# Two transformer layers: latent attention, then differential attention

A Trainium2 kernel in Tile, and a series of changes to it. Each change is traced through the code, then its result is given.

The kernel runs a multi-head latent attention layer and a differential attention layer over 1024 rows of width 1024, with adaptive norms and gates. TensorE works on pairs of high and low parts, so most products are three matmuls (two in a few places), and PSUM is split into tags S, T and A with two buffers each. SBUF work tiles are 49 pages of one tag, "pg", and intermediate rows pass through DRAM tiles. Each layer's attention loop is a software pipeline over units of one head and one 128-row query tile: in one step the scores, maximum and exponential belong to later units than the transposes, the value product takes a pair of units, and side work such as output weights is hung on chosen steps. Tile dependencies follow the order in which the code writes and reads each tile, and a slot is freed once all accesses to its tile are done.

## The inputs

The reference program's inputs, by name, type and shape:

~~~text
x: float32 [1, 1024, 1024]
c: float32 [1, 1024]
positions: int32 [1, 1024]
ada_w: float32 [2, 1024, 3072]
ada_b: float32 [2, 3072]
norm_g: float32 [2, 1024]
mla_w_in: float32 [1, 1024, 1696]
mla_q_norm_g: float32 [1, 384]
mla_w_q_up: float32 [1, 384, 1536]
mla_kv_norm_g: float32 [1, 256]
mla_w_kv_up: float32 [1, 256, 2048]
mla_w_o: float32 [1, 1024, 1024]
diff_w_in: float32 [1, 1024, 4096]
diff_lq1: float32 [1, 64]
diff_lk1: float32 [1, 64]
diff_lq2: float32 [1, 64]
diff_lk2: float32 [1, 64]
diff_head_g: float32 [1, 128]
diff_w_o: float32 [1, 1024, 1024]
final_g: float32 [1024]
~~~

## The kernel

This version passes the check below. Parts that the changes do not touch are left out, as marked.

~~~python
import math
from contextlib import ExitStack
import concourse.bass as bass
import concourse.tile as tile
from concourse import mybir
from concourse.masks import make_identity
F32 = mybir.dt.float32
F32R = mybir.dt.float32r
I32 = mybir.dt.int32
AF = mybir.ActivationFunctionType
ALU = mybir.AluOpType
AX = mybir.AxisListType
PSUM = bass.MemoryType.PSUM
DRAM = bass.MemoryType.DRAM
P = 128
D = 1024
NT = D // P
EPS = 1e-6
NPAGES = 49
AHEAD = 2
QR, KVR, ROPE = 384, 256, 32
LAT = QR + KVR + ROPE
# ... lines 23 to 26 left out
LINIT = 0.8 - 0.6 * math.exp(-0.3)
INV_FREQ = [
# ... lines 29 to 36 left out
ROUND = 1.5 * 2.0 ** 23
# ... lines 38 to 46 left out
def body(tc, x, c, positions, ada_w, ada_b, norm_g, mla_w_in, mla_q_norm_g, mla_w_q_up,
# ... lines 48 to 51 left out
    with ctx:
        const = ctx.enter_context(tc.tile_pool(name="const", bufs=1))
        pgp = ctx.enter_context(tc.tile_pool(name="pages", bufs=NPAGES))
        col = ctx.enter_context(tc.tile_pool(name="col", bufs=1))
        psp = ctx.enter_context(tc.tile_pool(name="ps", bufs=2, space=PSUM))
        drp = ctx.enter_context(tc.tile_pool(name="dr", bufs=1, space=DRAM))
        ctx.enter_context(tc.manual_schedule(engines={mybir.EngineType.PE, mybir.EngineType.SP}))
        uid = [0]
        def nm(s):
            uid[0] += 1
            return f"{s}_{uid[0]}"
        def page(shape=(P, D), dt=F32, name="pg"):
            return pgp.tile(list(shape), dt, tag="pg", name=nm(name))
        def S_():
            return psp.tile([P, 2, 512], F32, tag="S", name=nm("S"))
        def T_():
            return psp.tile([P, 512], F32, tag="T", name=nm("T"))
        def A_():
            return psp.tile([P, 512], F32, tag="A", name=nm("A"))
        def cl(n, tag, bufs=2, dt=F32):
            return col.tile([P, n], dt, tag=tag, bufs=bufs, name=nm(tag))
        def cst(shape, name, dt=F32):
            return const.tile(list(shape), dt, name=name)
        V, A, G, T = nc.vector, nc.scalar, nc.gpsimd, nc.tensor
        f = lambda ap: ap.bitcast(F32)
        def hi(eng, o, i):
            if eng == "A":
                A.activation(o, i, AF.Copy)
            elif eng == "V":
                V.tensor_copy(o, i)
            else:
                G.tensor_scalar(o, i, 1.0, 1.0, op0=ALU.mult, op1=ALU.mult)
        def lo(eng, o, i, h):
            (V if eng == "V" else G).tensor_tensor(o, i, f(h), op=ALU.subtract)
        def rsqrt_steps(v, y, t):
# ... lines 87 to 97 left out
        def rsqrt(v, n):
            y, t = cl(n, f"rsy{n}"), cl(n, f"rst{n}")
            for _ in rsqrt_steps(v, y, t):
                pass
            return y
        def mm3(ps, pairs, lh, ll, rh, rl):
            n = len(pairs)
            for i, k in enumerate(pairs):
                T.matmul(ps, lh(k), rh(k), start=i == 0, stop=False)
                T.matmul(ps, lh(k), rl(k), start=False, stop=False)
                T.matmul(ps, ll(k), rh(k), start=False, stop=i == n - 1)
        class Rows:
            def __init__(self, name):
                self.name = name
                self.t = {}
            def alloc(self, hf, js=range(4)):
                for j in js:
                    for z in range(2):
                        self.t[z, hf, j] = page((P, 2, 512), F32R, self.name)
            def half(self, z, k, hf):
                return self.t[z, hf, k // 2][:, k % 2, :]
            def tile(self, z, k, st):
                return self.half(z, k, st // 4)[:, (st % 4) * P:(st % 4 + 1) * P]
# ... lines 121 to 125 left out
        MAN = {mybir.EngineType.Activation, mybir.EngineType.DVE, mybir.EngineType.Pool}
# ... lines 127 to 134 left out
        def small_loads():
            R = lambda ap: ap.rearrange("(k p) -> k p", p=P)
# ... lines 137 to 143 left out
        def small_columns():
# ... lines 145 to 161 left out
            V.tensor_copy(posT, tp[:, 0:24])
        def norm_rows(src, e):
            norm_scale(src, row_sums(src), e)
        def row_sums(src):
            ss = cl(4, "ss")
            for j in range(4):
                A.activation(junk, src[j], AF.Square, accum_out=ss[:, j:j + 1])
            return ss
        def norm_scale(src, ss, e):
            ms = cl(4, "ms")
            V.tensor_scalar(ms, ss, 1.0 / D, EPS, op0=ALU.mult, op1=ALU.add)
            r = rsqrt(ms, 4)
            for j in range(4):
                (V if e[j % len(e)] == "V" else G).tensor_scalar(src[j], src[j], r[:, j:j + 1], 1.0, op0=ALU.mult, op1=ALU.mult)
        def transpose4(xn, kt, ps=T_):
            tp = ps()
            for j in range(4):
                T.transpose(tp[:, j * P:(j + 1) * P], xn[j][:, kt * P:(kt + 1) * P], ident)
            return tp
        def ada_acc(layer, part):
            def load(k):
                w = page(name="adaw")
                nc.sync.dma_start(w, ada_w[layer, k * P:(k + 1) * P, part * D:(part + 1) * D])
                return w
            ws = []
            for k in range(8 + AHEAD):
# ... lines 188 to 195 left out
                yield acc if k >= 0 else 1
        def ada_red(acc, red, part):
            for j in range(2):
                tp = T_()
                for i in range(4):
                    T.transpose(tp[:, i * P:(i + 1) * P], acc[:, (4 * j + i) * P:(4 * j + i + 1) * P], ident)
                V.tensor_reduce(red[:, part, 4 * j:4 * j + 4], tp.rearrange("p (a b) -> p a b", b=P),
                                axis=AX.X, op=ALU.add)
        def ada_cols(layer, accs):
            for part in range(2):
                for acc in ada_acc(layer, part):
                    yield
                accs.append(acc)
        def ada_cols_end(layer, accs, res):
            red = cst([P, 2, 8], f"ada{layer}")
            for part in range(2):
                ada_red(accs[part], red, part)
                yield
            b, a = red[:, 0, :], red[:, 1, :]
            V.tensor_tensor(red.rearrange("p a b -> p (a b)"), red.rearrange("p a b -> p (a b)"), ab[layer], op=ALU.add)
            V.scalar_tensor_tensor(a, a, 1.0, ng[layer], op0=ALU.add, op1=ALU.mult)
            res += [a, b]
        def ada_gate(layer):
            for acc in ada_acc(layer, 2):
                yield
            g = page(name="gate")
            nc.sync.dma_start(g[0:1, :], ada_b[layer:layer + 1, 2 * D:3 * D])
            yield
            V.tensor_tensor(acc[0:1, :], acc[0:1, :], g[0:1, :], op=ALU.add)
            yield
            for j in range(2):
                tp = A_()
                T.matmul(tp, ones, acc[:, j * 512:(j + 1) * 512], start=True, stop=True)
                A.activation(g[:, j * 512:(j + 1) * 512], tp, AF.Copy)
            yield
            nc.sync.dma_start(GD[layer], g)
        def row_load(src):
            t = page(name="row")
            nc.sync.dma_start(t, src)
            return t
        def wload(w, c0, n):
            kn = D // n
            raws = []
            for kk in range(8 // kn):
                raw = page((P, kn, n), name="wraw")
                nc.sync.dma_start(raw, w[kk * kn * P:(kk + 1) * kn * P, c0:c0 + n].rearrange("(j p) n -> p j n", p=P))
                raws.append(raw)
            return raws, kn
        def wsplit(raws, kn):
            tiles = []
            for raw in raws:
                shape = (P, kn, D // kn)
                h_, l_ = page(shape, F32R, "wh"), page(shape, F32R, "wl")
                hi("V", h_, raw)
                lo("P", l_, raw, h_)
                tiles.append((h_, l_))
            return (lambda k, s: tiles[k // kn][0][:, k % kn, s]), (lambda k, s: tiles[k // kn][1][:, k % kn, s])
        def silu_of(ps, o, n):
            e = page(name="sig")[:, 0:n]
            A.activation(e, ps, AF.Tanh, scale=0.5)
            V.tensor_scalar(e, e, 0.5, 0.5, op0=ALU.mult, op1=ALU.add)
            V.tensor_tensor(o, ps, e, op=ALU.mult)
        def wo_load(w, k):
            raw = page(name="woraw")
            nc.sync.dma_start(raw, w[k * P:(k + 1) * P, :])
            return raw
        def wo_split(raw, e):
            h_, l_ = page(dt=F32R, name="woh"), page(dt=F32R, name="wol")
            hi(e, h_, raw)
            lo("P", l_, raw, h_)
            return h_, l_
        def o_split(oT, og, hf, k):
            src = og[k][:, hf * 512:(hf + 1) * 512]
            hi("A", oT.half(0, k, hf), src)
            lo("V", oT.half(1, k, hf), src, oT.half(0, k, hf))
        def out_k(ps, st, oT, wo, k, ns=(0, 1)):
            for n in ns:
                cn = slice(n * 512, (n + 1) * 512)
                o = ps[n] if isinstance(ps, tuple) else ps[:, n]
                T.matmul(o, oT.tile(0, k, st), wo[k][0][:, cn], start=k == 0, stop=False)
                T.matmul(o, oT.tile(0, k, st), wo[k][1][:, cn], start=False, stop=False)
                T.matmul(o, oT.tile(1, k, st), wo[k][0][:, cn], start=False, stop=k == 7)
        def out_mm(ps, st, oT, wo, ks):
            for n in range(2):
                for k in ks:
                    out_k(ps, st, oT, wo, k, (n,))
        def project_out(st, oT, wo, gate, res, o, ps=None):
            if ps is None:
                ps = S_()
                out_mm(ps, st, oT, wo, range(8))
            if isinstance(ps, tuple):
                for n in range(2):
                    sl = slice(n * 512, (n + 1) * 512)
                    V.tensor_tensor(o[:, sl], ps[n], gate[:, sl], op=ALU.mult)
            else:
                V.tensor_tensor(o, ps.rearrange("p a b -> p (a b)"), gate, op=ALU.mult)
            G.tensor_tensor(o, o, res, op=ALU.add)
        def pump(g, n=1):
            for _ in range(n):
                if next(g, 0) == 0:
                    return
        NL = LAT // 2
        ab1, GD = [], drp.tile([2, P, D], F32, name="GD")
        wlp = []
        def wlat(k, n, z):
            u = (k * 2 + n) * 2 + z
            if u // 3 == len(wlp):
                wlp.append(page((P, 3, NL), F32R, "wlp"))
            return wlp[u // 3][:, u % 3, :]
        ab0 = cst([P, 2, 8], "ab0")
        hT = Rows("hT")
        acc3 = []
        half = lambda ps, n: (ps[n][:, 0:NL] if isinstance(ps, tuple) else ps[:, n, 0:NL])
        def lat_mm(ps, st, ks):
            for n in range(2):
                for k in ks:
                    o = half(ps, n)
                    T.matmul(o, hT.tile(0, k, st), wlat(k, n, 0), start=k == 0, stop=False)
                    T.matmul(o, hT.tile(0, k, st), wlat(k, n, 1), start=False, stop=False)
                    T.matmul(o, hT.tile(1, k, st), wlat(k, n, 0), start=False, stop=k == 7)
        def ada_load(c):
            ws = []
            for kk in range(2):
                for part in (0, 1):
                    w = page((P, 4, 256), name="adaw")
                    nc.sync.dma_start(w, ada_w[0, kk * 512:(kk + 1) * 512, part * D + c * 256:part * D + (c + 1) * 256]
                                      .rearrange("(j p) n -> p j n", p=P))
                    ws.append(w)
            return ws
        def wlat_load(c, ws):
            for kt in (2 * c, 2 * c + 1):
                w = page((P, 2, NL), name="wlat")
                nc.sync.dma_start(w.rearrange("p a b -> p (a b)"), mla_w_in[0, kt * P:(kt + 1) * P, 0:LAT])
                ws.append(w)
            return ws
        def ada_sums(c, ws):
            acc = accs[c] = page((P, 2, 256), name="acc")
            for k in range(8):
                for part in (0, 1):
                    w, a = ws[2 * (k // 4) + part][:, k % 4], acc[:, part]
                    if k == 0:
# ... lines 337 to 340 left out
        def lat_weights(c, ws):
            for kt in (2 * c, 2 * c + 1):
                w = ws[4 + kt - 2 * c]
                for n in range(2):
                    hi("A", wlat(kt, n, 0), w[:, n])
                    lo("P", wlat(kt, n, 1), w[:, n], wlat(kt, n, 0))
        def ada_turn(c):
            tp = T_()
            for i in range(4):
                T.transpose(tp[:, i * P:(i + 1) * P], accs[c][:, i // 2, (i % 2) * P:(i % 2 + 1) * P], ident)
            return tp
        def ada_columns(c, tp):
            cs = slice(2 * c, 2 * c + 2)
            V.tensor_reduce(ab0[:, :, cs], tp.rearrange("p (q a b) -> p q a b", q=2, b=P), axis=AX.X, op=ALU.add)
            V.tensor_tensor(ab0[:, :, cs], ab0[:, :, cs], ab[0].rearrange("p (a b) -> p a b", b=8)[:, :, cs], op=ALU.add)
            V.scalar_tensor_tensor(ab0[:, 1, cs], ab0[:, 1, cs], 1.0, ng[0][:, cs], op0=ALU.add, op1=ALU.mult)
# ... lines 357 to 368 left out
        def xload(st):
            t = page(name="x")
            nc.sync.dma_start(t, x[0, st * P:(st + 1) * P, :])
            xt.append(t)
# ... lines 373 to 488 left out
        OGD = drp.tile([8, P, D], F32, name="OGD")
        def gate_load(m):
            og[m] = page(name="og")
            nc.sync.dma_start(og[m], OGD[m])
# ... lines 493 to 521 left out
        RD = drp.tile([2, H0, ROPE, D], F32R, name="RD")
# ... lines 523 to 560 left out
        def rope_store(g, sl, rh, rl):
            for z, t in ((0, rh), (1, rl)):
                for X in range(2):
                    nc.sync.dma_start(f(RD[z, g * 8:(g + 1) * 8, X * 16:(X + 1) * 16, sl]), f(t[:, X, :]))
        Vt = {}
        Vw = {}
        def v_load(qd):
            raw = page((P, 2, 4, P), name="vraw")
            nc.sync.dma_start(raw.rearrange("p a b c -> p a (b c)"),
                              mla_w_kv_up[0, :, qd * 512:(qd + 1) * 512].rearrange("(j p) n -> p j n", p=P))
            return raw
        def v_split(raw):
            w = page((P, 2, 2, 256), F32R, "vw")
            for k in range(2):
                o = lambda z: w[:, z, k].rearrange("p (a b) -> p a b", b=64)
                hi("P", o(0), raw[:, k, :, 64:128])
                lo("P", o(1), raw[:, k, :, 64:128], o(0))
            return w
        def v_rows(qd, s2, psum=A_):
            w = Vw[qd]
            if s2 == 0:
# ... lines 582 to 607 left out
        def qk_split(raw, kraw):
# ... lines 609 to 614 left out
            return (lambda z, k: qw[:, z, k].rearrange("p a b -> p (a b)")), (lambda z, k: kw[:, z, k].rearrange("p a b -> p (a b)"))
        def q_half(pr, qw, hf, psum=A_):
            ps = psum()
            mm3(ps, range(3), lambda k: qw(0, k), lambda k: qw(1, k),
# ... lines 619 to 626 left out
            for i in range(2):
                q, src = Qt[2 * pr + i, hf], ps[i * 64:(i + 1) * 64, :]
                V.scalar_tensor_tensor(q[0:64, 1], src, SC0, f(q[0:64, 0]), op0=ALU.mult, op1=ALU.subtract)
        def k_half(pr, kw, hf, psum=A_):
            sl = slice(hf * 512, (hf + 1) * 512)
            ps = psum()
# ... lines 633 to 641 left out
        def transpose_unit(p, pth, ptl, j, n):
            tp = T_()
            for i in range(4):
                kt = 4 * n + i
                T.transpose(tp[:, i * P:(i + 1) * P], p[:, kt * P:(kt + 1) * P], ident)
            return tp
        def split_unit(tp, pth, ptl, j, n):
            src = tp.rearrange("p (a b) -> p a b", b=P)
            o = slice(j * P, (j + 1) * P)
            hi("A", pth[n][:, :, o], src)
            V.tensor_tensor(ptl[n][:, :, o], src, f(pth[n][:, :, o]), op=ALU.subtract)
        class Unit0:
            def __init__(self, u):
                self.h, self.qt = divmod(u, 8)
            def scores(self):
                q = Qt[self.h, self.qt // 4]
                b = self.h % 3
                sl = slice((self.qt % 4) * P, (self.qt % 4 + 1) * P)
                self.ps = S_()
                for n in range(2):
                    kn = slice(n * 512, (n + 1) * 512)
                    T.matmul(self.ps[:, n], q[:, 0, sl], Kh[b][:, kn], start=True, stop=False)
                    T.matmul(self.ps[:, n], q[:, 0, sl], Kl[b][:, kn], start=False, stop=False)
                    T.matmul(self.ps[:, n], q[:, 1, sl], Kh[b][:, kn], start=False, stop=True)
            def maximum(self):
                self.m = cl(1, "m", 4)
                V.tensor_reduce(self.m, self.ps, axis=AX.XY, op=ALU.max, negate=True)
            def softmax(self):
                l = cl(1, "l", 4)
                p = self.p = page(name="p")
                A.activation(p.rearrange("p (a b) -> p a b", b=512), self.ps, AF.Exp, bias=self.m, accum_out=l)
                V.reciprocal(l, l)
                G.tensor_scalar(p, p, l, 1.0, op0=ALU.mult, op1=ALU.mult)
        class Chunk:
            def __init__(self):
                self.h, self.l = [None] * 2, [None] * 2
            def transposes(self, unit):
                return [transpose_unit(unit.p, self.h, self.l, unit.qt % 2, n) for n in range(2)]
# ... lines 680 to 686 left out
        def pv0(h, ch):
            v = Vt[h]
            ps = A_()[:, 0:256]
            for z, t in enumerate((ch.h, ch.l)):
                for kt in range(8):
                    T.matmul(ps, v[:, kt, :], t[kt // 4][:, kt % 4, :], start=z + kt == 0, stop=z == 1 and kt == 7)
            return ps
# ... lines 694 to 701 left out
        fill = {}
        def at(step, fn):
            fill.setdefault(step, []).append(fn)
        W0 = {}
# ... lines 706 to 723 left out
        DD = drp.tile([8, P, D], F32, name="DD")
        def key_rows_load():
            krow = page(dt=I32, name="krow")
            nc.sync.dma_start(krow, positions[0:1, :].to_broadcast([P, D]))
            return (krow,)
# ... lines 729 to 736 left out
        def dist_tile(qt, kph, kpl):
            d = page(name="dist")
            V.tensor_scalar(d, kph, posT[:, 8 + qt:9 + qt], 65536.0, op0=ALU.subtract, op1=ALU.mult)
            V.scalar_tensor_tensor(d, kpl, posT[:, 16 + qt:17 + qt], d, op0=ALU.subtract, op1=ALU.add)
            return d
        def lambda_load():
            lp = page((1, 8, 64), name="lrow")
            for i, ap in enumerate((diff_lq1, diff_lk1, diff_lq2, diff_lk2)):
                nc.sync.dma_start(lp[:, i, :], ap[0:1, :])
            return lp
# ... lines 747 to 768 left out
        def ada_all():
            yield from ada_cols(1, accs1)
            yield from ada_gate(0)
        ada = ada_all()
        rw, qraws, stores = None, None, []
        for m in range(8):
# ... lines 775 to 799 left out
            if m == 6:
# ... lines 801 to 805 left out
                for hf in range(2):
                    k_half(0, kw, hf, T_)
                for hf in range(2):
                    q_half(0, qw, hf)
# ... lines 810 to 812 left out
        for i in range(4):
            v_rows(0, i, T_ if i % 2 else A_)
        NU = 8 * H0
        units = [Unit0(u) for u in range(NU)]
        chunks = [Chunk() for _ in range(NU // 2)]
        wo, wor, oT = [], [], Rows("oT")
        once = {}
        gg = ada_gate(1)
        for i in range(16):
            at(34 + 2 * i, lambda: pump(gg))
        at(NU - 2, lambda: once.update(gate=row_load(GD[0])))
        at(24, lambda: once.update(lp=lambda_row(lambda_load())))
        for i in range(3):
            at(27 + 2 * i, lambda: once.update(lam=next(once["lp"])))
        at(58, lambda: once.update(rows=key_rows_load()))
        at(60, lambda: once.update(keys=key_rows(*once["rows"])))
        for i in range(8):
            at(62 + 4 * i, lambda i=i: once.update(d=dist_tile(i, *once["keys"])))
            at(63 + 4 * i, lambda: A.activation(once["d"], once["d"], AF.Abs))
            at(64 + 4 * i, lambda i=i: nc.sync.dma_start(DD[i], once["d"]))
        ada1 = ada_cols_end(1, accs1, ab1)
        for i in (26, 28, 30):
            at(i, lambda: pump(ada1))
        for k in range(8):
            at(NU - 24 + 2 * k, lambda k=k: wor.append(wo_load(mla_w_o[0], k)))
            at(NU - 23 + 2 * k, lambda k=k: wo.append(wo_split(wor[k], "A")))
        at(NU - 10, lambda: oT.alloc(0))
        for k in range(7):
            at(NU - 10 + k // 2, lambda k=k: o_split(oT, og, 0, k))
        part = []
        with tc.manual_schedule(engines=MAN):
            for u in range(-2, NU + 2):
                if u + 2 < NU:
                    units[u + 2].scores()
                if 0 <= u + 1 < NU:
                    units[u + 1].softmax()
                if u in (NU - 2, NU):
                    part.append(S_())
                if u in (NU - 2, NU - 1):
                    for k in (range(4) if u < NU - 1 else range(4, 7)):
                        out_k(part[0], 0, oT, wo, k)
                done = u % 2 == 0 and u >= 2
                if done:
                    ch = u // 2 - 1
                    ps = pv0(ch // 4, chunks[ch])
                if u == NU:
                    out_mm(part[1], 1, oT, wo, range(7))
                if 0 <= u < NU:
                    tps = chunks[u // 2].transposes(units[u])
                if u + 2 < NU:
                    units[u + 2].maximum()
                if 0 <= u < NU:
                    chunks[u // 2].split(units[u], tps)
                if done:
                    out0(ch // 4, ch % 4, ps)
                for fn in fill.get(u, ()):
                    fn()
        A1, B1 = ab1
        X1 = drp.tile([D, D], F32, name="X1")
        OD = drp.tile([H1, P, D], F32, name="OD")
        hT = Rows("hT")
        def res_tile(src, st):
            t = page(name="res")
            nc.sync.dma_start(t, src[st * P:(st + 1) * P, :])
            return t
        def out_rows0(st, res):
            o = page(name="x1")
            if st < 2:
                out_mm(part[st], st, oT, wo, (7,))
            project_out(st, oT, wo, once["gate"], res, o, part[st] if st < 2 else None)
            nc.sync.dma_start(X1[st * P:(st + 1) * P, :], o)
            return o
        def h1_half(xn, hf):
            hT.alloc(hf)
            for kt in range(8):
                tp = transpose4(xn, kt, (lambda: S_()[:, 0]) if not kt & 2 else T_)
                t = page((P, 512), name="ht")
                if kt % 2 == 1:
                    V.tensor_scalar(t, tp, A1[:, kt:kt + 1], B1[:, kt:kt + 1], op0=ALU.mult, op1=ALU.add)
                    hi("A", hT.half(0, kt, hf), t)
                else:
                    A.activation(t, tp, AF.Identity, scale=A1[:, kt:kt + 1], bias=B1[:, kt:kt + 1])
                    hi("V", hT.half(0, kt, hf), t)
                lo("V" if kt % 2 else "P", hT.half(1, kt, hf), t, hT.half(0, kt, hf))
        class Head:
            def __init__(self, h):
                self.h = h
                self.kk, self.v, self.qq = None, None, [None] * 2
        heads = [Head(h) for h in range(H1)]
        COLS = {"Q": 0, "K": D, "V": 2 * D, "G": 3 * D}
        def block_load(kind, h):
            raw = page((P, 8, P), name="wblk")
            c0 = COLS[kind] + h * P
            nc.sync.dma_start(raw, diff_w_in[0, :, c0:c0 + P].rearrange("(j p) n -> p j n", p=P))
            return raw
        def block_split(raw):
            h_, l_ = page((P, 8, P), F32R, "wbh"), page((P, 8, P), F32R, "wbl")
            hi("V", h_, raw)
            lo("P", l_, raw, h_)
            return h_, l_
        def block_mm(ps, w, hf, ks):
            for k in ks:
                a, b = hT.half(0, k, hf), hT.half(1, k, hf)
                T.matmul(ps, w[0][:, k], a, start=k == 0, stop=False)
                T.matmul(ps, w[0][:, k], b, start=False, stop=False)
                T.matmul(ps, w[1][:, k], a, start=False, stop=k == 7)
        def k_done(hd, hf, ps):
# ... lines 920 to 922 left out
            for c_ in range(2):
                r, q = slice(c_ * 64, (c_ + 1) * 64), slice(64 - c_ * 64, 128 - c_ * 64)
                hi("A", hd.kk[c_][r, sl], ps[r, :])
            yield
            for c_ in range(2):
                r, q = slice(c_ * 64, (c_ + 1) * 64), slice(64 - c_ * 64, 128 - c_ * 64)
                t = hd.kk[c_]
                V.tensor_tensor(t[q, sl], ps[r, :], f(t[r, sl]), op=ALU.subtract)
        def q_done(hd, hf, ps):
            if hf == 0:
                hd.ql = page(dt=F32R, name="QL")
            t = hd.qq[hf] = page((P, 2, 512), F32R, "QQ")
            sl = slice(hf * 512, (hf + 1) * 512)
            sc = 0.125 * 2.0 ** (hd.h + 1)
            for c_ in range(2):
                r, q = slice(c_ * 64, (c_ + 1) * 64), slice(64 - c_ * 64, 128 - c_ * 64)
                A.activation(t[r, c_], ps[r, :], AF.Copy, scale=sc)
                A.activation(t[q, c_], ps[r, :], AF.Copy, scale=sc)
            yield
            for c_ in range(2):
                r = slice(c_ * 64, (c_ + 1) * 64)
                V.scalar_tensor_tensor(hd.ql[r, sl], ps[r, :], sc, f(t[r, c_]), op0=ALU.mult, op1=ALU.subtract)
        def v_done(hd, hf, ps):
            hd.vt = page((P, 512), name="vt")
            A.activation(hd.vt, ps, AF.Copy)
            yield
        def v_turn(hd, hf):
            tp = T_()
            for i in range(4):
                T.transpose(tp[:, i * P:(i + 1) * P], hd.vt[:, i * P:(i + 1) * P], ident)
# ... lines 953 to 955 left out
            o = slice(4 * hf, 4 * hf + 4)
            hi("A", hd.v[0][:, o], src)
            V.tensor_tensor(hd.v[1][:, o], src, f(hd.v[0][:, o]), op=ALU.subtract)
        def g_done(hd, hf, ps):
            if hf == 0:
                hd.g = page(name="GT")
            g = hd.g[:, hf * 512:(hf + 1) * 512]
            A.activation(g, ps, AF.Tanh, scale=0.5)
            yield
            V.tensor_scalar(g, g, 0.5, 0.5, op0=ALU.mult, op1=ALU.add)
            V.scalar_tensor_tensor(g, ps, hg, g, op0=ALU.mult, op1=ALU.mult)
        DONE = {"Q": q_done, "K": k_done, "V": v_done, "G": g_done}
        o_split(oT, og, 0, 7)
        res = res_tile(x[0], 0)
        x1 = []
        oT.alloc(1)
        for st in range(4):
            rn = res_tile(x[0], st + 1)
            x1.append(out_rows0(st, res))
            res = rn
            for k in (2 * st, 2 * st + 1):
                o_split(oT, og, 1, k)
        nlam = cst([P, 1], "nlam")
        tp = T_()
        T.matmul(tp[:, 0:1], ones[0:1, :], once["lam"], start=True, stop=True)
        V.tensor_copy(nlam, tp[:, 0:1])
        xn = x1
        norm_rows(xn, "VP")
        x1 = []
        FIRST = ["K", "Q"]
        raws, wb = [], []
        for st in range(4, 8):
            rn = res_tile(x[0], st + 1) if st < 7 else None
            if 4 < st < 7:
                raws.append(block_load(FIRST[st - 5], 0))
            if st > 5:
                wb.append(block_split(raws[st - 6]))
            x1.append(out_rows0(st, res))
            res = rn
            if st == 4:
                h1_half(xn, 0)
        xn = x1
        norm_rows(xn, "VVP")
        raws = {0: block_load("V", 0), 1: block_load("K", 1)}
        for hf in range(2):
            for i, kind in enumerate(FIRST[:2 - hf]):
                ps = A_()
                block_mm(ps, wb[i], hf, range(8))
                for _ in DONE[kind](heads[0], hf, ps):
                    pass
                if hf == 0 and i == 1:
                    h1_half(xn, 1)
        class Unit1:
            def __init__(self, u):
                self.u = u
                self.h, self.qt = divmod(u, 8)
                self.ps, self.p, self.m = [None] * 2, [None] * 2, [None] * 2
            def scores(self, c_):
                hd = heads[self.h]
                q, k = hd.qq[self.qt // 4], hd.kk[c_]
                sl = slice((self.qt % 4) * P, (self.qt % 4 + 1) * P)
                r = slice(c_ * 64, (c_ + 1) * 64)
                ps = self.ps[c_] = S_()
                for n in range(2):
                    kn = slice(n * 512, (n + 1) * 512)
                    T.matmul(ps[:, n], q[:, c_, sl], k[:, kn], start=True, stop=False)
                    T.matmul(ps[:, n], hd.ql[r, self.qt * P:(self.qt + 1) * P], k[r, kn], start=False, stop=True)
            def maximum(self, c_):
                m = self.m[c_] = cl(1, "m1", 6)
                p = self.p[c_] = page(name="p")
                V.tensor_tensor_reduce(out=p, in0=self.ps[c_].rearrange("p a b -> p (a b)"), in1=dist[self.u],
                                       op0=ALU.subtract, op1=ALU.max, scale=1.0, scalar=-3.0e38, accum_out=m)
                V.tensor_scalar(m, m, -(2.0 ** -(self.h + 1)), None, op0=ALU.mult)
            def exp(self, c_):
                p = self.p[c_]
                if c_ == 1:
                    self.l1 = cl(1, "l1", 4)
                A.activation(p, p, AF.Exp, bias=self.m[c_], scale=2.0 ** -(self.h + 1),
                             accum_out=L0[self.h][:, self.qt:self.qt + 1] if c_ == 0 else self.l1)
            def ratio(self):
                V.reciprocal(self.l1, self.l1)
                V.scalar_tensor_tensor(self.l1, L0[self.h][:, self.qt:self.qt + 1], nlam, self.l1, op0=ALU.mult, op1=ALU.mult)
            def combine(self):
                p0, p1 = self.p
                G.tensor_scalar(p1, p1, self.l1, 1.0, op0=ALU.mult, op1=ALU.mult)
                G.tensor_tensor(p0, p0, p1, op=ALU.add)
                self.p = p0
        def pv1(acc, h, ch):
            v = heads[h].v
            ps = acc[:, 0:256]
            for j, (z, t) in enumerate(((0, ch.h), (1, ch.h), (0, ch.l))):
                for k in range(8):
                    T.matmul(ps, v[z][:, k, :], t[k // 4][:, k % 4, :], start=j + k == 0, stop=j == 2 and k == 7)
        def out1(h, qc, t):
            tp = T_()
            for j in range(2):
                T.transpose(tp[:, j * P:(j + 1) * P], t[:, j * P:(j + 1) * P], ident)
# ... lines 1053 to 1056 left out
        def finish1(h):
            ss, l0, o = SS[h], L0[h], O1[h]
            ms, t, y = cl(8, "oms"), cl(8, "ort"), cl(8, "ory")
            V.tensor_tensor(ms, l0, l0, op=ALU.mult)
            yield 1
            V.tensor_scalar(ss, ss, 1.0 / P, None, op0=ALU.mult)
            yield 1
            V.scalar_tensor_tensor(ms, ms, EPS, ss, op0=ALU.mult, op1=ALU.add)
            yield 1
            yield from rsqrt_steps(ms, y, t)
            for qt in range(8):
                V.tensor_scalar(o[:, qt], o[:, qt], y[:, qt:qt + 1], None, op0=ALU.mult)
                if qt % 2:
                    yield 1
        def finish1b(h):
            o, g = O1[h], heads[h].g
            for n in range(2):
                tp = T_()
                for i in range(4):
                    T.transpose(tp[:, i * P:(i + 1) * P], o[:, 4 * n + i], ident)
                sl = slice(n * 512, (n + 1) * 512)
                V.tensor_tensor(g[:, sl], tp, g[:, sl], op=ALU.mult)
            if h < 6:
                nc.sync.dma_start(OD[h], g)
            else:
                og[h] = g
        og, O1, SS, L0, dist = {}, {}, {}, {}, {}
        wo, wor, oT = [], [], Rows("oT")
        NU = 8 * H1
        units = [Unit1(u) for u in range(NU)]
        chunks = [Chunk() for _ in range(NU // 2)]
        blocks = [("V", 0)]
        for h in range(1, H1):
            blocks += [("K", h), ("Q", h), ("V", h), ("G", h - 1)]
        blocks.append(("G", H1 - 1))
        NB = len(blocks)
        def dist_load(u):
            if u < NU:
                dist[u] = page(name="dist")
                nc.sync.dma_start(dist[u], DD[u % 8])
        wq = wb[1]
        wb = {0: block_split(raws[0])}
        for u in range(2):
            dist_load(u)
        LATE = 2 * NB - 1
        SH = -1
        DOUBLE = (48,51,54,57,)
        starts, nu = {}, 0
        for u in range(-1, NU + 1):
            n = 2 if u in DOUBLE else 1
            starts[u] = list(range(nu, nu + n))
            nu += n
        with tc.manual_schedule(engines=MAN):
            fin = iter(())
            pend, turn, outs = iter(()), None, None
            for u in range(-1, NU + 1):
                nxs = [units[v] for v in starts[u] if v < NU]
                for nx in nxs:
                    dist_load(nx.u + 2)
                b, hf = divmod(u + 1, 2)
                if hf == 1 and b + 2 < NB:
                    raws[b + 2] = block_load(*blocks[b + 2])
                for nx in nxs:
                    if nx.qt == 0:
                        O1[nx.h], SS[nx.h], L0[nx.h] = page((P, 8, P), name="o"), cl(8, "oss", 3), cl(8, "l0", 3)
                if u < 0:
                    ps = A_()
                    block_mm(ps, wq, 1, range(4))
                for nx in nxs[:1]:
                    nx.scores(0)
                    nx.scores(1)
                if u < 0:
                    block_mm(ps, wq, 1, range(4, 8))
                next(pend, 0)
                if outs:
                    t = cl(256, "ot")
                    A.activation(t, outs[2][:, 0:256], AF.Copy)
                for nx in nxs[:1]:
                    nx.maximum(0)
                    nx.exp(0)
                cur = 0 <= u < NU
                if cur:
                    tps = chunks[u // 2].transposes(units[u])
                for nx in nxs[:1]:
                    nx.maximum(1)
                    nx.exp(1)
                    if u < 0:
                        pend = q_done(heads[0], 1, ps)
                        next(pend)
                    next(pend, 0)
                    nx.ratio()
                    nx.combine()
                if cur:
                    chunks[u // 2].split(units[u], tps)
                for nx in nxs[1:]:
                    nx.scores(0)
                    nx.scores(1)
                    for c_ in range(2):
                        nx.maximum(c_)
                        nx.exp(c_)
                    nx.ratio()
                    nx.combine()
                next(pend, 0)
                blk = b < NB
                if blk:
                    kind, h = blocks[b]
                    ps = A_()
                    block_mm(ps, wb[b], hf, range(8))
                if turn:
                    v_turn(*turn)
                    turn = None
                if outs:
                    out1(outs[0], outs[1], t)
# ... lines 1170 to 1174 left out
                if blk:
                    pend = DONE[kind](heads[h], hf, ps)
                    if kind == "V":
                        turn = heads[h], hf
                    if hf == 0 and b + 1 < NB:
                        wb[b + 1] = block_split(raws[b + 1])
                if cur and u % 2 == 1:
                    acc = A_()
                    pv1(acc, u // 8, chunks[u // 2])
                    outs = u // 8, (u // 2) % 4, acc
                if u >= 8 and u % 8 == 0:
                    fin = finish1(u // 8 - 1)
                j = u - LATE - SH
                if 0 <= j < 4:
                    for k in (2 * j, 2 * j + 1):
                        wor.append(wo_load(diff_w_o[0], k))
                        if k < 6:
                            og[k] = page(name="og")
                            nc.sync.dma_start(og[k], OD[k])
                if j == 0:
                    oT.alloc(0, (0, 1))
                if j == 2:
                    oT.alloc(0, (2, 3))
                if 1 <= j < 4:
                    for k in (2 * j - 2, 2 * j - 1):
                        wo.append(wo_split(wor[k], "A"))
                        o_split(oT, og, 0, k)
                if j == 2:
                    part = [S_(), S_()]
                if j >= 2:
                    for k in (2 * j - 4, 2 * j - 3):
                        for st in range(2):
                            if k < 6:
                                out_k(part[st], st, oT, wo, k)
        kd = min(6, 2 * (NU - LATE - SH) - 2)
        fg = page(name="fg")
        nc.sync.dma_start(fg, final_g.unsqueeze(0).to_broadcast([P, D]))
        part.append((A_(), A_()))
        wo.append(wo_split(wor[6], "A"))
        wo.append(wo_split(wor[7], "A"))
        for k in range(8):
            if k == 5:
                for _ in fin:
                    pass
                finish1b(7)
            if k >= 6:
                o_split(oT, og, 0, k)
            for st in range(3):
                if st == 2 or k >= kd:
                    out_k(part[st], st, oT, wo, k)
        oT.alloc(1)
        for k in range(8):
            o_split(oT, og, 1, k)
        gate = row_load(GD[1])
        def rows_norm(st, o):
            ss = cl(1, "fss")
            A.activation(junk, o, AF.Square, accum_out=ss)
            V.tensor_scalar(ss, ss, 1.0 / D, EPS, op0=ALU.mult, op1=ALU.add)
            r = rsqrt(ss, 1)
            V.scalar_tensor_tensor(o, o, r, fg, op0=ALU.mult, op1=ALU.mult)
            nc.sync.dma_start(out[0, st * P:(st + 1) * P, :], o)
        res, last = res_tile(X1, 0), None
        for st in range(7):
            rn = res_tile(X1, st + 1)
            o = page(name="x2")
            project_out(st, oT, wo, gate, res, o, part[st] if st < 3 else None)
            res = rn
            if last:
                rows_norm(*last)
            last = st, o
        ps, ss, o = (A_(), A_()), cl(2, "fs2"), page(name="x2")
        for n in range(2):
            sl = slice(n * 512, (n + 1) * 512)
            for k in range(8):
                out_k(ps, 7, oT, wo, k, (n,))
            if n == 0:
                rows_norm(*last)
            V.tensor_tensor(o[:, sl], ps[n], gate[:, sl], op=ALU.mult)
            V.tensor_tensor(o[:, sl], o[:, sl], res[:, sl], op=ALU.add)
            A.activation(junk[:, sl], o[:, sl], AF.Square, accum_out=ss[:, n:n + 1])
            (G if n == 0 else V).tensor_tensor(o[:, sl], o[:, sl], fg[:, sl], op=ALU.mult)
        V.tensor_tensor(ss[:, 0:1], ss[:, 0:1], ss[:, 1:2], op=ALU.add)
        V.tensor_scalar(ss[:, 0:1], ss[:, 0:1], 1.0 / D, EPS, op0=ALU.mult, op1=ALU.add)
        r = rsqrt(ss[:, 0:1], 1)
        A.activation(o[:, 0:512], o[:, 0:512], AF.Copy, scale=r)
        V.tensor_scalar(o[:, 512:D], o[:, 512:D], r, None, op0=ALU.mult)
        for n in range(2):
            sl = slice(n * 512, (n + 1) * 512)
            nc.sync.dma_start(out[0, 7 * P:8 * P, sl], o[:, sl])
INS=['x','c','positions','ada_w','ada_b','norm_g','mla_w_in','mla_q_norm_g','mla_w_q_up','mla_kv_norm_g','mla_w_kv_up','mla_w_o','diff_w_in','diff_lq1','diff_lk1','diff_lq2','diff_lk2','diff_head_g','diff_w_o','final_g']
def kernel(**inputs):
# ... lines 1266 to 1272 left out
    for name in INS:
        a = np.ascontiguousarray(inputs[name])
        arrays[f"in_{name}_dram"] = a
        args.append(nc.dram_tensor(f"in_{name}_dram", a.shape, mybir.dt.from_np(a.dtype), kind="ExternalInput").ap())
    args.append(nc.dram_tensor("out_0_dram", (1,1024,1024), mybir.dt.float32, kind="ExternalOutput").ap())
# ... lines 1278 to 1282 left out
~~~

## The check

Each version is built for the chip and then run in the instruction-level simulator with its race detector on. The run must end, and the outputs must be finite and agree with the reference within bounds. A version can fail by a data race (a PSUM bank conflict among them), a semaphore race, a deadlock, NaN or inf, wrong values, a read of memory that it has not written, or a refusal by the build. The simulator fills memory that was never written with NaN and refuses most reads of bytes that still belong to an earlier tile. Tile gives a tile its slot at its first write; tiles of one tag take their slots in the order in which the code first writes them, while other ready work may be reordered; a deadlock over slots is found when the kernel is built.

## Change 1, to the kernel above

This one passes the check and is taken as given; some later changes start from it.

~~~diff
--- before.py
+++ after.py
@@ -259,10 +259,10 @@
             raw = page(name="woraw")
             nc.sync.dma_start(raw, w[k * P:(k + 1) * P, :])
             return raw
-        def wo_split(raw, e):
+        def wo_split(raw, e, e2="P"):
             h_, l_ = page(dt=F32R, name="woh"), page(dt=F32R, name="wol")
             hi(e, h_, raw)
-            lo("P", l_, raw, h_)
+            lo(e2, l_, raw, h_)
             return h_, l_
         def o_split(oT, og, hf, k):
             src = og[k][:, hf * 512:(hf + 1) * 512]
@@ -1081,7 +1081,7 @@
             else:
                 og[h] = g
         og, O1, SS, L0, dist = {}, {}, {}, {}, {}
-        wo, wor, oT = [], [], Rows("oT")
+        wo, wor, oT, part = [], [], Rows("oT"), []
         NU = 8 * H1
         units = [Unit1(u) for u in range(NU)]
         chunks = [Chunk() for _ in range(NU // 2)]
~~~

## Change 2, to the kernel above

~~~diff
--- before.py
+++ after.py
@@ -834,11 +834,11 @@
         for i in (26, 28, 30):
             at(i, lambda: pump(ada1))
         for k in range(8):
-            at(NU - 24 + 2 * k, lambda k=k: wor.append(wo_load(mla_w_o[0], k)))
-            at(NU - 23 + 2 * k, lambda k=k: wo.append(wo_split(wor[k], "A")))
-        at(NU - 10, lambda: oT.alloc(0))
+            at(NU - 16 + 2 * k, lambda k=k: wor.append(wo_load(mla_w_o[0], k)))
+            at(NU - 15 + 2 * k, lambda k=k: wo.append(wo_split(wor[k], "A")))
+        at(NU - 4, lambda: oT.alloc(0))
         for k in range(7):
-            at(NU - 10 + k // 2, lambda k=k: o_split(oT, og, 0, k))
+            at(NU - 4 + k // 2, lambda k=k: o_split(oT, og, 0, k))
         part = []
         with tc.manual_schedule(engines=MAN):
             for u in range(-2, NU + 2):
@@ -885,9 +885,9 @@
         def h1_half(xn, hf):
             hT.alloc(hf)
             for kt in range(8):
-                tp = transpose4(xn, kt, (lambda: S_()[:, 0]) if not kt & 2 else T_)
+                tp = transpose4(xn, kt, (lambda: S_()[:, 0]) if kt & 2 else T_)
                 t = page((P, 512), name="ht")
-                if kt % 2 == 1:
+                if kt % 2:
                     V.tensor_scalar(t, tp, A1[:, kt:kt + 1], B1[:, kt:kt + 1], op0=ALU.mult, op1=ALU.add)
                     hi("A", hT.half(0, kt, hf), t)
                 else:
@@ -995,10 +995,10 @@
             if st == 4:
                 h1_half(xn, 0)
         xn = x1
-        norm_rows(xn, "VVP")
+        norm_rows(xn, "VP")
         raws = {0: block_load("V", 0), 1: block_load("K", 1)}
         for hf in range(2):
-            for i, kind in enumerate(FIRST[:2 - hf]):
+            for i, kind in enumerate(FIRST):
                 ps = A_()
                 block_mm(ps, wb[i], hf, range(8))
                 for _ in DONE[kind](heads[0], hf, ps):
@@ -1125,8 +1125,6 @@
                 for nx in nxs[:1]:
                     nx.scores(0)
                     nx.scores(1)
-                if u < 0:
-                    block_mm(ps, wq, 1, range(4, 8))
                 next(pend, 0)
                 if outs:
                     t = cl(256, "ot")
@@ -1140,9 +1138,6 @@
                 for nx in nxs[:1]:
                     nx.maximum(1)
                     nx.exp(1)
-                    if u < 0:
-                        pend = q_done(heads[0], 1, ps)
-                        next(pend)
                     next(pend, 0)
                     nx.ratio()
                     nx.combine()
@@ -1157,6 +1152,14 @@
                     nx.ratio()
                     nx.combine()
                 next(pend, 0)
+                j = u - LATE - SH
+                if j == 2:
+                    part = [S_(), S_()]
+                if j >= 2:
+                    for k in (2 * j - 4, 2 * j - 3):
+                        for st in range(2):
+                            if k < 6:
+                                out_k(part[st], st, oT, wo, k)
                 blk = b < NB
                 if blk:
                     kind, h = blocks[b]
@@ -1184,7 +1187,6 @@
                     outs = u // 8, (u // 2) % 4, acc
                 if u >= 8 and u % 8 == 0:
                     fin = finish1(u // 8 - 1)
-                j = u - LATE - SH
                 if 0 <= j < 4:
                     for k in (2 * j, 2 * j + 1):
                         wor.append(wo_load(diff_w_o[0], k))
@@ -1199,13 +1201,6 @@
                     for k in (2 * j - 2, 2 * j - 1):
                         wo.append(wo_split(wor[k], "A"))
                         o_split(oT, og, 0, k)
-                if j == 2:
-                    part = [S_(), S_()]
-                if j >= 2:
-                    for k in (2 * j - 4, 2 * j - 3):
-                        for st in range(2):
-                            if k < 6:
-                                out_k(part[st], st, oT, wo, k)
         kd = min(6, 2 * (NU - LATE - SH) - 2)
         fg = page(name="fg")
         nc.sync.dma_start(fg, final_g.unsqueeze(0).to_broadcast([P, D]))
~~~

The change issues the first layer's wo loads, wo splits and o_split calls later, computes both halves of head 0's Q before the second loop, and moves the part matmuls earlier within a step. Two things are to be checked: whether each oT half that out_k reads at NU - 2 and NU - 1 is already written, and whether the remaining block_mm(ps, wq, 1, range(4)) leaves nothing dependent on ps.

Within a step the `for fn in fill.get(u, ()):` loop comes last, after the `out_k` calls. `NU - 15 + 2 * k` puts the split of `wo[6]` at step NU - 3, so the weights are there. `oT.alloc(0)` at NU - 4 only creates tiles; `NU - 4 + k // 2` writes k = 0, 1 at NU - 4, k = 2, 3 at NU - 3, k = 4, 5 at NU - 2 and k = 6 at NU - 1. `out_k` takes `range(4)` at NU - 2 and `range(4, 7)` at NU - 1. Only k = 6 has its read and its write in one step, with the read first.

k = 6 and 7 share page `t[z, 0, 3]`, and `o_split(oT, og, 0, 7)` stands after the loop, so nothing has written that page. The matmul on `oT.tile(0, 6, 0)` reads bytes still owned by an earlier "pg" tile; a chip would add stale data to `part[0]`.

At u = -1 the four-k `block_mm` fills a fresh `A_()` tile. `pend` is empty, and `ps` is rebound for ("V", 0), so no later instruction reads that tile. The earlier read decides.

Verdict: it reads memory that it has not written, or goes out of bounds.

Result: the version read memory that it had not written, or went out of bounds.

~~~text
RuntimeError: Attempt to read data for sbuf tensor oT_1639_8274 (id: 1095) accessed memory that's potentially conflicting with
  - woraw_1611_8179 (line 64, 
~~~

## Change 3, on top of change 1

~~~diff
--- before.py
+++ after.py
@@ -1081,7 +1081,7 @@
             else:
                 og[h] = g
         og, O1, SS, L0, dist = {}, {}, {}, {}, {}
-        wo, wor, oT, part = [], [], Rows("oT"), []
+        wo, wor, oT = [], [], Rows("oT")
         NU = 8 * H1
         units = [Unit1(u) for u in range(NU)]
         chunks = [Chunk() for _ in range(NU // 2)]
@@ -1099,7 +1099,10 @@
         for u in range(2):
             dist_load(u)
         LATE = 2 * NB - 1
-        SH = -1
+        WLOAD = {58: (0,1,), 59: (2,3,), 60: (4,5,), 61: (6,7,)}
+        WSPLIT = {59: (0,1,), 60: (2,3,), 61: (4,5,)}
+        WFILL = {61: (0,1,), 62: (2,3,), 63: (4,5,)}
+        OALLOC = {58: (0,1,), 60: (2,3,)}
         DOUBLE = (48,51,54,57,)
         starts, nu = {}, 0
         for u in range(-1, NU + 1):
@@ -1157,6 +1160,11 @@
                     nx.ratio()
                     nx.combine()
                 next(pend, 0)
+                for k in WFILL.get(u, ()):
+                    if not part:
+                        part += [S_(), S_()]
+                    for st in range(2):
+                        out_k(part[st], st, oT, wo, k)
                 blk = b < NB
                 if blk:
                     kind, h = blocks[b]
@@ -1184,29 +1192,16 @@
                     outs = u // 8, (u // 2) % 4, acc
                 if u >= 8 and u % 8 == 0:
                     fin = finish1(u // 8 - 1)
-                j = u - LATE - SH
-                if 0 <= j < 4:
-                    for k in (2 * j, 2 * j + 1):
-                        wor.append(wo_load(diff_w_o[0], k))
-                        if k < 6:
-                            og[k] = page(name="og")
-                            nc.sync.dma_start(og[k], OD[k])
-                if j == 0:
-                    oT.alloc(0, (0, 1))
-                if j == 2:
-                    oT.alloc(0, (2, 3))
-                if 1 <= j < 4:
-                    for k in (2 * j - 2, 2 * j - 1):
-                        wo.append(wo_split(wor[k], "A"))
-                        o_split(oT, og, 0, k)
-                if j == 2:
-                    part = [S_(), S_()]
-                if j >= 2:
-                    for k in (2 * j - 4, 2 * j - 3):
-                        for st in range(2):
-                            if k < 6:
-                                out_k(part[st], st, oT, wo, k)
-        kd = min(6, 2 * (NU - LATE - SH) - 2)
+                for k in WLOAD.get(u, ()):
+                    wor.append(wo_load(diff_w_o[0], k))
+                    if k < 6:
+                        og[k] = page(name="og")
+                        nc.sync.dma_start(og[k], OD[k])
+                oT.alloc(0, OALLOC.get(u, ()))
+                for k in WSPLIT.get(u, ()):
+                    wo.append(wo_split(wor[k], "A", "V" if k in () else "P"))
+                    o_split(oT, og, 0, k)
+        kd = len(sum(WFILL.values(), ()))
         fg = page(name="fg")
         nc.sync.dma_start(fg, final_g.unsqueeze(0).to_broadcast([P, D]))
         part.append((A_(), A_()))
@@ -1217,7 +1212,7 @@
                 for _ in fin:
                     pass
                 finish1b(7)
-            if k >= 6:
+            if k > 5:
                 o_split(oT, og, 0, k)
             for st in range(3):
                 if st == 2 or k >= kd:
~~~

The change replaces the j-based output-projection schedule with tables WLOAD, WSPLIT, WFILL and OALLOC, moves the out_k calls earlier in the step, and drops part from the list initialisation before the second loop. Two things are to be checked: whether part[0] and part[1] are live S_() tiles of this phase when WFILL first runs, and whether WSPLIT writes each wo[k] and oT half before out_k reads it.

The first loop appends one `S_()` tile to `part` at NU - 2 and one at NU. The second phase's line is `wo, wor, oT = [], [], Rows("oT")`, so at u = 61 `part` still has those two entries. `if not part:` is false, and `out_k` writes into the first layer's tiles.

A tile is released only after all its accessors, which for these two now include `out_k` at u = 61 to 63 and the final `project_out` for st = 0 and 1. Tag "S" has two slots, and both stay taken. `out_rows0(2)` passes ps=None, so `project_out` calls `S_()`: two slots, two held, a third wanted. The result of `out_rows0(2)` is in `x1`; `h1_half(xn, 0)` turns it into hT, hT feeds every head, the heads' outputs become oT, and `out_k` at u = 61 reads oT. The release therefore waits for matmuls that wait for the release.

WSPLIT fills k = 0 to 5 at steps 59, 60 and 61, two steps ahead of WFILL at 61, 62 and 63. That order holds, but the circle over S is already closed.

Verdict: it deadlocks.

Result: the version deadlocked.

~~~text
DeadlockException: Deadlock detected!
Tile S_1684_8545 (needed by I-8546, InstMatmult from kernel.py::275) is waiting for a slot of tag 'S' of pool 'ps' (bufs=2); all of that tag's slots are held by S_1654_8333, S_1666_8431.
If the tiles on a line above must be live at the same time, raise bufs= for their tag or give some of them another tag.
  line 1273, in kernel: with tile.TileContext(nc, schedule_with_timeline_sim=True) as tc:
~~~

## Change 4, on top of change 1

~~~diff
--- before.py
+++ after.py
@@ -1099,7 +1099,10 @@
         for u in range(2):
             dist_load(u)
         LATE = 2 * NB - 1
-        SH = -1
+        WLOAD = {58: (0,1,), 59: (2,3,), 60: (4,5,), 61: (6,7,)}
+        WSPLIT = {59: (0,1,), 60: (2,3,), 61: (4,5,)}
+        WFILL = {61: (0,1,), 62: (2,3,), 63: (4,5,)}
+        OALLOC = {58: (0,1,), 60: (2,3,)}
         DOUBLE = (48,51,54,57,)
         starts, nu = {}, 0
         for u in range(-1, NU + 1):
@@ -1119,14 +1122,9 @@
                 for nx in nxs:
                     if nx.qt == 0:
                         O1[nx.h], SS[nx.h], L0[nx.h] = page((P, 8, P), name="o"), cl(8, "oss", 3), cl(8, "l0", 3)
-                if u < 0:
-                    ps = A_()
-                    block_mm(ps, wq, 1, range(4))
                 for nx in nxs[:1]:
                     nx.scores(0)
                     nx.scores(1)
-                if u < 0:
-                    block_mm(ps, wq, 1, range(4, 8))
                 next(pend, 0)
                 if outs:
                     t = cl(256, "ot")
@@ -1157,6 +1155,11 @@
                     nx.ratio()
                     nx.combine()
                 next(pend, 0)
+                for k in WFILL.get(u, ()):
+                    if not part:
+                        part += [S_(), S_()]
+                    for st in range(2):
+                        out_k(part[st], st, oT, wo, k)
                 blk = b < NB
                 if blk:
                     kind, h = blocks[b]
@@ -1184,29 +1187,16 @@
                     outs = u // 8, (u // 2) % 4, acc
                 if u >= 8 and u % 8 == 0:
                     fin = finish1(u // 8 - 1)
-                j = u - LATE - SH
-                if 0 <= j < 4:
-                    for k in (2 * j, 2 * j + 1):
-                        wor.append(wo_load(diff_w_o[0], k))
-                        if k < 6:
-                            og[k] = page(name="og")
-                            nc.sync.dma_start(og[k], OD[k])
-                if j == 0:
-                    oT.alloc(0, (0, 1))
-                if j == 2:
-                    oT.alloc(0, (2, 3))
-                if 1 <= j < 4:
-                    for k in (2 * j - 2, 2 * j - 1):
-                        wo.append(wo_split(wor[k], "A"))
-                        o_split(oT, og, 0, k)
-                if j == 2:
-                    part = [S_(), S_()]
-                if j >= 2:
-                    for k in (2 * j - 4, 2 * j - 3):
-                        for st in range(2):
-                            if k < 6:
-                                out_k(part[st], st, oT, wo, k)
-        kd = min(6, 2 * (NU - LATE - SH) - 2)
+                for k in WLOAD.get(u, ()):
+                    wor.append(wo_load(diff_w_o[0], k))
+                    if k < 6:
+                        og[k] = page(name="og")
+                        nc.sync.dma_start(og[k], OD[k])
+                oT.alloc(0, OALLOC.get(u, ()))
+                for k in WSPLIT.get(u, ()):
+                    wo.append(wo_split(wor[k], "A", "V" if k in () else "P"))
+                    o_split(oT, og, 0, k)
+        kd = len(sum(WFILL.values(), ()))
         fg = page(name="fg")
         nc.sync.dma_start(fg, final_g.unsqueeze(0).to_broadcast([P, D]))
         part.append((A_(), A_()))
@@ -1217,7 +1207,7 @@
                 for _ in fin:
                     pass
                 finish1b(7)
-            if k >= 6:
+            if k > 5:
                 o_split(oT, og, 0, k)
             for st in range(3):
                 if st == 2 or k >= kd:
~~~

The change replaces the j-based output-projection schedule with tables WLOAD, WSPLIT, WFILL and OALLOC, and removes the A_() allocation and both block_mm calls with wq at u < 0. Two things are to be checked: whether ps holds head 0's second-half Q product when q_done(heads[0], 1, ps) reads it, and whether WSPLIT writes each wo[k] and oT half before WFILL's out_k reads it.

`for i, kind in enumerate(FIRST[:2 - hf]):` runs K and Q for hf = 0 but K alone for hf = 1. The last binding of `ps` before the second loop is therefore the `A_()` tile of `block_mm(ps, wb[0], 1, range(8))`, head 0's K product for columns 512 to 1023. The deleted lines were the only ones that multiplied by `wq`, and the only ones that rebound `ps` at u = -1 before `q_done(heads[0], 1, ps)`. `pend = q_done(heads[0], 1, ps)` remains, so it scales the K product and stores its high part in `qq[1]` and the rest in the second half of `ql`. The tile is fully written, and this access keeps its slot, so the read itself is legal.

WSPLIT writes k = 0 to 5 at the ends of steps 59, 60 and 61; WFILL reads them at 61, 62 and 63. OALLOC precedes at 58 and 60. `part` starts as an empty list, so `if not part:` takes two new S tiles at u = 61. This place holds.

`scores` for head 0 with qt 4 to 7 reads `qq[1]` and `ql`, so it forms K times K. Rows 512 to 1023 get finite but wrong attention from that head.

Verdict: it gives wrong values.

Result: the version gave wrong values.

~~~text
output 0 (1, 1024, 1024): relative error 1.891e-01 (under 2e-2 is asked for); farthest at (0, 950, 93): -4.744608402252197 for 3.6482982635498047
~~~
